# Decoder layer: mixer, cross-attention, top-4 mixture of experts, final norm

A Trainium2 kernel in raw Bass, and a series of changes to it. Each change is traced through the code, then its result is given.

Each engine runs its own program in one block, and semaphores alone order them. The matrix products and transposes up to the routing tables are jobs in a fixed `ORDER` over eight PSUM banks. PE raises `bank_full` when a job's bank is filled, and the ScalarE or VectorE reader raises `bank_free` when it has been emptied. The expert stage loops over at most `NBLK` blocks of 128 gathered rows: Pool gathers token rows into `xg`, PE runs the gate/up and down products against weights that SP streams in, ScalarE and VectorE apply the gated activation, and Pool scatters the weighted results with accumulation into `acc_d`. Buffers such as `nrm` and `hT` are reused between stages, so the counts on `gathered`, `added`, `y_ready`, `bias_ready` and similar semaphores keep old readers ahead of new writers.

## The inputs

The reference program's inputs, by name, type and shape:

~~~text
x: float32 [1, 512, 1024]
mem: float32 [1, 256, 1024]
norm_mix_g: float32 [1, 1024]
w_in: float32 [1, 1024, 2064]
w_pool: float32 [1, 4, 128, 128]
pool_scale: float32 [1, 512]
w_gate_up: float32 [1, 16, 256]
b_gate_up: float32 [1, 256]
gla_norm_g: float32 [1, 128]
w_out: float32 [1, 1024, 1024]
norm_xattn_g: float32 [1, 1024]
norm_mem_g: float32 [1, 1024]
w_xq: float32 [1, 1024, 1024]
w_xk: float32 [1, 1024, 1024]
w_xv: float32 [1, 1024, 1024]
w_xo: float32 [1, 1024, 1024]
norm_moe_g: float32 [1, 1024]
w_router: float32 [1, 1024, 32]
b_router: float32 [1, 32]
w_gu: float32 [1, 32, 1024, 2048]
b_gu: float32 [1, 32, 2048]
w_dn: float32 [1, 32, 1024, 1024]
b_dn: float32 [1, 32, 1024]
norm_final_g: float32 [1024]
~~~

## The kernel

This version passes the check below. Parts that the changes do not touch are left out, as marked.

~~~python
from contextlib import ExitStack
import concourse.bass as bass
from concourse import mybir
F32 = mybir.dt.float32
BF16 = mybir.dt.bfloat16
I32 = mybir.dt.int32
U32 = mybir.dt.uint32
ALU = mybir.AluOpType
ACT = mybir.ActivationFunctionType
AX = mybir.AxisListType
P = 128
EPS = 1e-6
WINDOWS = (2, 4, 8, 16)
PAD = 16
GATE_NORMALIZER = 16.0
SWIGLU_LIMIT = 7.0
SWIGLU_ALPHA = 1.702
CHUNK = 64
SUB = 32
NSUB = P // SUB
NCOL = P // SUB
def job_order():
# ... lines 23 to 34 left out
    o += [("o", h) for h in range(4)]
    o += [("V", m, n) for m in range(2) for n in range(2)]
    o += [("ss", h) for h in range(4)]
    o += [("x1", t, n) for t in range(4) for n in range(2)]
    o += [("h2t", t, h) for t in range(4) for h in range(2)]
    o += [("Q", f) for f in range(8)]
    o += [("sc", h, a) for h in range(4) for a in range(2)]
    o += [("pt", h, m) for h in range(4) for m in range(2)]
    o += [("O", h, c) for h in range(4) for c in range(2)]
    o += [("x2", t, n) for t in range(4) for n in range(2)]
    o += [("h3t", t, h) for t in range(4) for h in range(2)]
    o += [("lg",), ("rank",), ("tab",), ("meta",)]
    return o
ORDER = job_order()
JOB = {name: n for n, name in enumerate(ORDER)}
def decoder_layer(nc, a, out):
    T, D = a["x"].shape[1:]
    M = a["mem"].shape[1]
    E = a["w_gu"].shape[1]
    F = a["w_dn"].shape[2]
    TT, KD, KF, MT = T // P, D // P, F // P, M // P
    TOPK = 4
    MAX_EXTRA = T * TOPK // (P + 1)
    NBLK = E + MAX_EXTRA
    NB = NBLK + 1
    GK = 2
    NG = KD // GK
    FQ, DQ = F // NCOL, D // NCOL
    x_d = a["x"].rearrange("o (t p) d -> p (o t) d", p=P)
    mem_d = a["mem"].rearrange("o (t p) d -> p (o t) d", p=P)
    out_d = out.rearrange("o (t p) d -> p (o t) d", p=P)
    w_in_d = a["w_in"].rearrange("o (k p) n -> p (o k) n", p=P)
    wsq = {n: a[n].rearrange("o (k p) n -> p (o k) n", p=P) for n in ("w_out", "w_xq", "w_xk", "w_xv", "w_xo")}
    h3_d = nc.dram_tensor("h3_rows", (T, D), F32).ap()
    acc_d = nc.dram_tensor("acc_rows", (T * NCOL, DQ), F32).ap()
    acc_tok = acc_d.rearrange("(t p j) d -> p t (j d)", p=P, j=NCOL)
    h3_tok = h3_d.rearrange("(t p) d -> p t d", p=P)
    with ExitStack() as ctx:
        def sb(name, shape, dt=F32):
            return ctx.enter_context(nc.sbuf_tensor(name, shape, dt))
        def sem(name):
            return ctx.enter_context(nc.semaphore(name))
        W = sb("weights", [P, 3 * 8192])
        x_sb = sb("x_sb", [P, TT, D])
        nrm = sb("nrm", [P, 4096])
        hT = sb("hT", [P, KD, T])
        mixT = sb("mixT", [P, KD, T])
        qreg = sb("qreg", [P, 4096])
        KT = sb("KT", [P, KD, M])
        V = sb("V", [P, MT, D])
# ... lines 85 to 97 left out
        inv_cnt = sb("inv_cnt", [P, PAD])
        eps_c = sb("eps_c", [P, 1])
        pool_end = sb("pool_end", [1, 2])
        soft = sb("soft", [P, 4, 16])
        sel = sb("sel", [P, SUB], BF16)
        ctl = sb("ctl", [1, 2, 64], I32)
        cur_i = sb("cur_i", [P, 8], I32)
        cur_g = sb("cur_g", [P, 4])
        w_in_cols = a["w_in"].shape[2]
        assert w_in_cols == 2064
        R0, R1, R2 = W[:, 0:8192], W[:, 8192:16384], W[:, 16384:24576]
        w_u = R0[:, 0:4096].rearrange("p (k n) -> p k n", k=KD)
# ... lines 110 to 129 left out
        QT = qreg[:, :].rearrange("p (f n) -> p f n", f=8)
# ... lines 131 to 138 left out
        def rt(lo, n):
            return qreg[:, lo:lo + n]
# ... lines 141 to 174 left out
        b_all = hflat[:, 0:3072]
        assert NB == 48 and 2 * F + D == 3072
        xg = nrm[:, 0:1024]
        a_sb = nrm[:, 1024:2048].rearrange("p (s n) -> p s n", s=4)
        y_sb = nrm[:, 2048:3072].rearrange("p (s n) -> p s n", s=4)
        up_sb = nrm[:, 3072:4096].rearrange("p (s n) -> p s n", s=4)
        xT = hflat[:, 0:1024].rearrange("p (k n) -> p k n", k=8)
        aT = hflat[:, 1024:2048].rearrange("p (s c n) -> p s c n", s=4, c=2)
        gm_sb = hflat[:, 2048:3072].rearrange("p (s n) -> p s n", s=4)
        sg_sb = hflat[:, 3072:4096].rearrange("p (s n) -> p s n", s=4)
        wg = W[:, 0:16384].rearrange("p (k h n) -> p k h n", k=KD, h=2)
        wd = W[:, 16384:24576].rearrange("p (k n) -> p k n", k=KF)
        PS = [ctx.enter_context(nc.psum_tensor(f"bank{i}", [P, 512], F32)) for i in range(8)]
        bank_full = [sem(f"bank_full{i}") for i in range(8)]
        bank_free = [sem(f"bank_free{i}") for i in range(8)]
        x_in = [sem("x_in0"), sem("x_in1")]
        mem_in, small_in, g_in, consts = sem("mem_in"), sem("small_in"), sem("g_in"), sem("consts")
        w_landed = {n: sem(f"landed_{n}") for n in ("qk", "lr", "v", "u", "r", "w_xk", "w_xv", "w_out", "w_xq", "w_xo")}
        g_used = sem("g_used")
        sq_sum = sem("sq_sum")
        normed = sem("normed")
        gl = sem("gate_logs")
        gd = sem("gate_dve")
        kd_ready, pooled, states, osq_ready, mixed = sem("kd_ready"), sem("pooled"), sem("states"), sem("osq_ready"), sem("mixed")
        sig_ready = sem("sig_ready")
        maxed, exped, prob_ready = sem("maxed"), sem("exped"), sem("prob_ready")
        act_step, dve_step, pool_step = sem("act_step"), sem("dve_step"), sem("pool_step")
        h3_out, acc_out, ctl_in = sem("h3_out"), sem("acc_out"), sem("ctl_in")
        top_ready, gate_exp, mask_ready, vals_ready, vals_used = sem("top_ready"), sem("gate_exp"), sem("mask_ready"), sem("vals_ready"), sem("vals_used")
        tables_ready = sem("tables_ready")
        bias_in, bias_ready = sem("bias_in"), sem("bias_ready")
        gu_in = [sem(f"gu_in{g}") for g in range(NG)]
        dn_in = [sem(f"dn_in{g}") for g in range(NG)]
        gu_used, dn_used = sem("gu_used"), sem("dn_used")
        row_picked, sel_ready, gathered, xt_full, xT_ready = sem("row_picked"), sem("sel_ready"), sem("gathered"), sem("xt_full"), sem("xT_ready")
        gu_full, gate_min, sig_done, a_ready = sem("gu_full"), sem("gate_min"), sem("sig_done"), sem("a_ready")
        at_full, aT_ready, dn_full, y_ready, added = sem("at_full"), sem("aT_ready"), sem("dn_full"), sem("y_ready"), sem("added")
        moe_step = sem("moe_step")
        all_added, final_in, out_done = sem("all_added"), sem("final_in"), sem("out_done")
        block = ctx.enter_context(nc.Block())
        def full(eng, *job):
            n = JOB[job]
            eng.wait_ge(bank_full[n % 8], n // 8 + 1)
            return PS[n % 8]
        def freed(job):
            return bank_free[JOB[job] % 8]
        def evacuated(eng, *job):
            n = JOB[job]
            eng.wait_ge(bank_free[n % 8], n // 8 + 1)
        NORMS = [("x", t) for t in range(TT)] + [("mem", t) for t in range(MT)] + [("x1", t) for t in range(TT)] + \
                [("x2", t) for t in range(TT)] + [("out", t) for t in range(TT)]
        NORM = {n: i for i, n in enumerate(NORMS)}
        G_LOADS = ["norm_mix_g", "norm_mem_g", "norm_xattn_g", "norm_moe_g", "norm_final_g"]
        @block.sync
        def _(sp):
            def load_g(i):
                if i:
                    sp.wait_ge(g_used, i)
                src = a[G_LOADS[i]]
                src = src if i < 4 else src.rearrange("(o d) -> o d", o=1)
                sp.dma_start(gbc[:, :], src.to_broadcast([P, D])).then_inc(g_in, 16)
            sp.dma_start(x_sb[:, 0:2, :], x_d[:, 0:2, :]).then_inc(x_in[0], 16)
            load_g(0)
            sp.dma_start(w_lr, w_in_d[:, :, 1536:1552], allow_slow_non_contiguous=True).then_inc(w_landed["lr"], 16)
            sp.dma_start(x_sb[:, 2:4, :], x_d[:, 2:4, :]).then_inc(x_in[1], 16)
            sp.dma_start(w_qk, w_in_d[:, :, 512:1024]).then_inc(w_landed["qk"], 16)
            sp.dma_start(w_v, w_in_d[:, :, 1024:1536]).then_inc(w_landed["v"], 16)
# ... lines 242 to 273 left out
            sp.wait_ge(tables_ready, 1)
            blocks = sp.value_load(ctl[0:1, 1, 63:64], min_val=E, max_val=NBLK)
            with sp.Fori(1, NBLK) as b:
                with sp.If(b < blocks):
                    e = sp.value_load(ctl[0:1, 1, bass.ds(b, 1)], min_val=0, max_val=E - 1)
                    w_gu_e = a["w_gu"][0, bass.ds(e, 1)].rearrange("o (k p) n -> p (o k) n", p=P)
# ... lines 280 to 284 left out
                    for g in range(NG):
                        sp.wait_ge(dn_used, NG * b - NG + g + 1)
                        sp.dma_start(wd[:, GK * g:GK * g + GK, :],
                                     w_dn_e[:, GK * g:GK * g + GK, :]).then_inc(dn_in[g], 16)
            sp.wait_ge(all_added, 1)
            load_g(4)
            sp.dma_start(x_sb[:, :, :], acc_tok).then_inc(final_in, 16)
        @block.scalar
        def _(act):
            steps = [0]
            def step(ins):
                steps[0] += 1
                ins.then_inc(act_step, 1)
                act.wait_ge(act_step, steps[0])
# ... lines 299 to 308 left out
            def squares(name, t, src, dst):
                n = NORM[name, t]
                step(act.activation(dst, src, ACT.Square, scale=float(D) ** -0.5, accum_out=stat[:, 0, n:n + 1]))
                act.activation(stat[:, 1, n:n + 1], stat[:, 0, n:n + 1], ACT.Sqrt, bias=eps_c[:, 0:1]).then_inc(sq_sum, 1)
            def copy_bank(job, dst, src=None, **kw):
                ps = full(act, *job)
                act.activation(dst, ps[:, :] if src is None else src(ps), ACT.Copy, **kw).then_inc(freed(job), 1)
            act.wait_ge(consts, 4)
            for t in range(TT):
                act.wait_ge(x_in[t // 2], 16)
                squares("x", t, x_sb[:, t, :], nrm_t[:, t, :])
            for t in range(TT):
                copy_bank(("xt", t, 1), hT[:, 4:8, t * P:t * P + P], lambda ps: ps[:, :].rearrange("p (k n) -> p k n", k=4))
# ... lines 322 to 369 left out
            for m in range(2):
                copy_bank(("V", m, 1), V[:, m, 512:1024])
            for h in range(4):
                ps = full(act, "ss", h)
                if h:
                    act.wait_ge(mixed, h)
                act.activation(gc[:, 0, :], ps[:, :], ACT.Sqrt, bias=eps_c[:, 0:1]).then_inc(freed(("ss", h)), 1)
            for t in range(TT):
                evacuated(act, "x1", t, 0)
                evacuated(act, "x1", t, 1)
                if t == 0:
                    for m in range(2):
                        evacuated(act, "V", m, 1)
                    full(act, "V", 1, 1)
                    act.wait_ge(mixed, 4)
                squares("x1", t, x_sb[:, t, :], nrm_t[:, t, :])
            for t in range(TT):
                copy_bank(("h2t", t, 1), hT[:, 4:8, t * P:t * P + P], lambda ps: ps[:, :].rearrange("p (k n) -> p k n", k=4))
            for f in range(8):
                copy_bank(("Q", f), QT[:, f, :], scale=float(D // 4) ** -0.5)
            for h in range(4):
                for t in range(4):
                    act.wait_ge(maxed, 4 * h + 2 * (t // 2) + 2)
                    ps = full(act, "sc", h, t // 2)
                    if h == t == 0:
                        evacuated(act, "h2t", 3, 0)
                        evacuated(act, "h2t", 3, 1)
                    act.activation(prob[:, h, t, :], ps[:, (t % 2) * M:(t % 2) * M + M], ACT.Exp,
                                   bias=soft[:, 0, 4 * h + t:4 * h + t + 1],
                                   accum_out=soft[:, 1, 4 * h + t:4 * h + t + 1]).then_inc(exped, 1)
            for h in range(4):
                copy_bank(("pt", h, 1), pT[:, h, 1, :])
                copy_bank(("O", h, 1), mixT[:, 2 * h + 1, :])
            for t in range(TT):
                evacuated(act, "x2", t, 0)
                evacuated(act, "x2", t, 1)
                if t == 0:
                    for h in range(4):
                        for m in range(2):
                            evacuated(act, "pt", h, m)
                squares("x2", t, x_sb[:, t, :], nrm_t[:, t, :])
            act.wait_ge(bias_ready, 2)
            for t in range(TT):
                copy_bank(("h3t", t, 1), hT[:, 4:8, t * P:t * P + P], lambda ps: ps[:, :].rearrange("p (k n) -> p k n", k=4))
            act.wait_ge(top_ready, 1)
            for t in range(TT):
                act.activation(gate4[:, t, :], top8[:, t, 0:4], ACT.Exp, bias=gsum[:, t:t + 1],
                               accum_out=gsum[:, 4 + t:5 + t]).then_inc(gate_exp, 1)
            act.wait_ge(tables_ready, 1)
            blocks = act.value_load(ctl[0:1, 1, 63:64], min_val=E, max_val=NBLK)
            with act.Fori(0, NBLK) as b:
                with act.If(b < blocks):
                    act.wait_ge(xt_full, b + 1)
                    for i in range(2):
                        act.activation(xT[:, 4 * i:4 * i + 4, :], PS[i][:, :].rearrange("p (k n) -> p k n", k=4),
                                       ACT.Copy).then_inc(xT_ready, 1)
                    for i in range(2):
                        act.wait_ge(gate_min, 2 * b + i + 1)
                        act.activation(sg_sb[:, 2 * i:2 * i + 2, :], gm_sb[:, 2 * i:2 * i + 2, :], ACT.Sigmoid,
                                       scale=SWIGLU_ALPHA).then_inc(sig_done, 1)
                    for s in range(NSUB):
                        act.wait_ge(at_full, NSUB * b + s + 1)
                        act.activation(aT[:, s, :, :].rearrange("p c n -> p (c n)"), PS[4 + s][:, 0:256],
                                       ACT.Copy).then_inc(aT_ready, 1)
            for t in range(TT):
                act.wait_ge(final_in, 16)
                squares("out", t, x_sb[:, t, :], nrm_t[:, t, :])
            for t in range(TT):
                act.wait_ge(normed, NORM["out", t] + 1)
# ... lines 439 to 441 left out
        def _(pe):
            def bank(*job):
                n = JOB[job]
                if n >= 8:
                    pe.wait_ge(bank_free[n % 8], n // 8)
                return PS[n % 8]
            def fills(job):
                return bank_full[JOB[job] % 8]
            def turn(job, src, width=P):
                ps = bank(*job)
                for i in range(4):
                    last = pe.transpose(ps[:, i * P:(i + 1) * P], src(i), ident[:, :])
                last.then_inc(fills(job), 1)
            def product(job, lhsT, rhs, n, width=512, rows=P, finish=True):
                ps = bank(*job)
                for k in range(n):
                    last = pe.matmul(ps[0:rows, 0:width], lhsT(k), rhs(k), start=(k == 0), stop=(k == n - 1))
                return last.then_inc(fills(job), 1)
# ... lines 460 to 627 left out
            def rows_turn(b):
                pe.wait_ge(gathered, 16 * b + 16)
                for i in range(8):
                    last = pe.transpose(PS[i // 4][:, (i % 4) * P:(i % 4 + 1) * P], xg[:, i * P:(i + 1) * P], ident[:, :])
                last.then_inc(xt_full, 1)
            pe.wait_ge(tables_ready, 1)
            pe.wait_ge(bias_ready, 2)
            blocks = pe.value_load(ctl[0:1, 1, 63:64], min_val=E, max_val=NBLK)
            rows_turn(0)
            with pe.Fori(0, NBLK) as b:
                with pe.If(b < blocks):
                    n_sub = pe.value_load(ctl[0:1, 0, bass.ds(b, 1)], min_val=0, max_val=NSUB)
                    pe.wait_ge(xT_ready, 2 * b + 2)
                    pe.wait_ge(sel_ready, b + 1)
                    def gate_up(s, g):
                        for j in range(NCOL):
                            ps = PS[s][SUB * j:SUB * (j + 1), :].rearrange("p (h n) -> p h n", h=2)
                            if g == 0:
                                pe.matmul(ps, sel[:, :], bias3[:, 0:2 * F].rearrange("p (h n) -> p h n", h=2)[:, :, j * FQ:(j + 1) * FQ],
                                          start=True, stop=False)
                        for k in range(GK * g, GK * g + GK):
                            for j in range(NCOL):
                                ps = PS[s][SUB * j:SUB * (j + 1), :].rearrange("p (h n) -> p h n", h=2)
                                last = pe.matmul(ps, xT[:, k, SUB * s:SUB * (s + 1)], wg[:, k, :, j * FQ:(j + 1) * FQ],
                                                 start=False, stop=(k == KD - 1))
                        return last
                    def down(s, g):
                        if g == 0:
                            for j in range(NCOL):
                                pe.matmul(PS[4 + s][SUB * j:SUB * (j + 1), 0:DQ], sel[:, :],
                                          bias3[:, 2 * F + j * DQ:2 * F + (j + 1) * DQ], start=True, stop=False)
                        for k in range(GK * g, GK * g + GK):
                            for j in range(NCOL):
                                last = pe.matmul(PS[4 + s][SUB * j:SUB * (j + 1), 0:DQ],
                                                 aT[:, s, k % 2, SUB * (k // 2):SUB * (k // 2 + 1)],
                                                 wd[:, k, j * DQ:(j + 1) * DQ], start=False, stop=(k == KF - 1))
                        return last
                    for g in range(NG):
                        pe.wait_ge(gu_in[g], 16 * b + 16)
                        for s in range(NSUB - 1, 0, -1):
                            with pe.If(n_sub > s):
                                gate_up(s, g)
                        gate_up(0, g).then_inc(gu_used, 1)
                    for s in range(NSUB):
                        pe.wait_ge(a_ready, 2 * b + s // 2 + 1)
                        pe.wait_ge(y_ready, NSUB * b)
                        for c in range(2):
                            last = pe.transpose(PS[4 + s][:, c * P:(c + 1) * P], a_sb[:, s, c * P:(c + 1) * P], ident[:, :])
                        last.then_inc(at_full, 1)
                    with pe.If(b + 1 < blocks):
                        rows_turn(b + 1)
                    pe.wait_ge(aT_ready, NSUB * b + NSUB)
                    for g in range(NG):
                        pe.wait_ge(dn_in[g], 16 * b + 16)
                        for s in range(NSUB - 1, 0, -1):
                            with pe.If(n_sub > s):
                                down(s, g)
                        down(0, g).then_inc(dn_used, 1)
        @block.vector
        def _(dve):
            steps = [0]
            def step(ins):
                steps[0] += 1
                ins.then_inc(dve_step, 1)
                dve.wait_ge(dve_step, steps[0])
            def norm(name, t, src, g):
                n = NORM[name, t]
                dve.wait_ge(sq_sum, n + 1)
                dve.wait_ge(g_in, 16 * (g + 1))
                step(dve.reciprocal(stat[:, 2, n:n + 1], stat[:, 1, n:n + 1]))
                return dve.scalar_tensor_tensor(out=nrm_t[:, t, :], in0=src, scalar=stat[:, 2, n:n + 1], in1=gbc[:, :],
                                                op0=ALU.mult, op1=ALU.mult).then_inc(normed, 1)
            def copy_bank(job, dst, src=None):
                ps = full(dve, *job)
                dve.tensor_copy(dst, ps[:, :] if src is None else src(ps)).then_inc(freed(job), 1)
            def gains_used(n):
                dve.wait_ge(normed, n)
                dve.engine_nop().then_inc(g_used, 1)
            step(dve.memset(pool_s[:, :, 0:PAD], 0.0))
            step(dve.memset(u_sb[:, :, 0:PAD], 0.0))
            for t in range(TT):
                norm("x", t, x_sb[:, t, :], 0)
            gains_used(TT)
            for t in range(TT):
# ... lines 712 to 721 left out
            for p in range(2):
# ... lines 723 to 729 left out
                dve.wait_ge(gd, 2 * p + 2)
                dve.engine_nop().then_inc(freed(("gate", p)), 1)
            keep = pool_s[:, 0, PAD:PAD + T]
            step(dve.memset(keep, 1.0))
# ... lines 734 to 758 left out
            for p in range(2):
                even, odd = full(dve, "ds", p, 0), full(dve, "ds", p, 1)
                step(dve.memset(S_prev[:, p, 0, :], 0.0))
                for c in range(7):
                    src = (even, odd)[c % 2][:, (c // 2) * P:(c // 2 + 1) * P]
                    step(dve.scalar_tensor_tensor(out=S_prev[:, p, c + 1, :], in0=S_prev[:, p, c, :],
                                                  scalar=soft[:, 2 + p, c:c + 1], in1=src, op0=ALU.mult, op1=ALU.add))
                dve.engine_nop().then_inc(freed(("ds", p, 0)), 1)
                dve.engine_nop().then_inc(freed(("ds", p, 1)), 1)
                dve.engine_nop().then_inc(states, 1)
            for h in range(4):
                ps = full(dve, "att", h)
# ... lines 771 to 806 left out
            def residual(job, t, n):
                ps = full(dve, *job)
                dve.tensor_tensor(x_sb[:, t, n * 512:(n + 1) * 512], x_sb[:, t, n * 512:(n + 1) * 512], ps[:, :],
                                  ALU.add).then_inc(freed(job), 1)
            for t in range(TT):
                for n in range(2):
                    residual(("x1", t, n), t, n)
            for t in range(TT):
                norm("x1", t, x_sb[:, t, :], 2)
            gains_used(2 * TT + MT)
            for t in range(TT):
                copy_bank(("h2t", t, 0), hT[:, 0:4, t * P:t * P + P], lambda ps: ps[:, :].rearrange("p (k n) -> p k n", k=4))
            for h in range(4):
                for t in range(4):
                    ps = full(dve, "sc", h, t // 2)
                    dve.tensor_reduce(soft[:, 0, 4 * h + t:4 * h + t + 1], ps[:, (t % 2) * M:(t % 2) * M + M], AX.X, ALU.max,
                                      negate=True).then_inc(maxed, 1)
                for t in range(4):
                    i = 4 * h + t
                    dve.wait_ge(exped, i + 1)
                    step(dve.reciprocal(soft[:, 2, i:i + 1], soft[:, 1, i:i + 1]))
                    dve.tensor_scalar(prob[:, h, t, :], prob[:, h, t, :], soft[:, 2, i:i + 1], None, ALU.mult).then_inc(prob_ready, 1)
                    if t % 2:
                        dve.engine_nop().then_inc(freed(("sc", h, t // 2)), 1)
            for h in range(4):
                copy_bank(("pt", h, 0), pT[:, h, 0, :])
                copy_bank(("O", h, 0), mixT[:, 2 * h, :])
            dve.wait_ge(bias_in, 16 * 6)
            step(dve.tensor_copy(bias3[0:32, :], b_all[0:32, :]))
            step(dve.tensor_copy(bias3[32:64, :], b_all[32:64, :]))
            step(dve.tensor_tensor(b_all[32:64, :], b_all[32:64, :], bias3[32:64, :], ALU.subtract))
            step(dve.tensor_copy(bias3[32:64, :], b_all[32:64, :]))
            dve.engine_nop().then_inc(bias_ready, 1)
            for t in range(TT):
                for n in range(2):
                    residual(("x2", t, n), t, n)
            for t in range(TT):
                norm("x2", t, x_sb[:, t, :], 3)
            gains_used(3 * TT + MT)
            dve.wait_ge(bias_ready, 2)
            for t in range(TT):
                copy_bank(("h3t", t, 0), hT[:, 0:4, t * P:t * P + P], lambda ps: ps[:, :].rearrange("p (k n) -> p k n", k=4))
            ps = full(dve, "lg")
            dve.wait_ge(consts, 5)
            for t in range(TT):
                step(dve.tensor_tensor(logits[:, t, :], ps[:, t * E:(t + 1) * E], b_rt[:, :], ALU.add))
                step(dve.max(top8[:, t, :], logits[:, t, :]))
                step(dve.max_index(idx8[:, t, :], top8[:, t, :], logits[:, t, :]))
                step(dve.tensor_scalar(gsum[:, t:t + 1], top8[:, t, 0:1], -1.0, None, ALU.mult))
            dve.engine_nop().then_inc(top_ready, 1)
            dve.tensor_copy(idxf, idx8[:, :, 0:4]).then_inc(freed(("lg",)), 1)
            evacuated(dve, "lg")
            for k in range(4):
                for t in range(TT):
                    step(dve.tensor_scalar(oh[:, k, t, :], iota_e[:, :], idxf[:, t, k:k + 1], None, ALU.is_equal))
            step(dve.tensor_tensor(maskf, oh[:, 0], oh[:, 1], ALU.add))
            step(dve.tensor_tensor(maskf, maskf, oh[:, 2], ALU.add))
            step(dve.tensor_tensor(maskf, maskf, oh[:, 3], ALU.add))
            dve.tensor_copy(maskb, maskf).then_inc(mask_ready, 1)
            dve.wait_ge(gate_exp, TT)
            step(dve.reciprocal(gsum[:, 4:8], gsum[:, 4:8]))
            for t in range(TT):
# ... lines 869 to 901 left out
            step(dve.tensor_scalar(nsubf[:, 0:E], cnt, 0.0, None, ALU.is_gt))
            for i in range(1, NSUB):
                step(dve.scalar_tensor_tensor(out=nsubf[:, 0:E], in0=cnt, scalar=float(i * SUB), in1=nsubf[:, 0:E], op0=ALU.is_gt, op1=ALU.add))
            step(dve.memset(nsubf[:, E:NB], float(NSUB)))
            step(dve.tensor_copy(ebc[:, 0:E], iota_e[:, :]))
            for i in range(NB - E):
# ... lines 908 to 913 left out
            dve.wait_ge(vals_used, 4 * TT)
            ps = PS[JOB["tab",] % 8]
            dve.tensor_copy(tabv.rearrange("p c b -> p (c b)"), ps[:, 0:2 * NB]).then_inc(vals_ready, 1)
            dve.wait_ge(vals_ready, 4 * TT + 1)
            dve.tensor_scalar(gidx, tabv[:, 0, :], -1.0, 0.0, ALU.add, ALU.max).then_inc(freed(("tab",)), 1)
            evacuated(dve, "tab")
            ps = full(dve, "meta")
            dve.tensor_copy(meta.rearrange("p s c b -> p (s c b)"), ps[:, 0:8 * NB]).then_inc(freed(("meta",)), 1)
            evacuated(dve, "meta")
            for s in range(NSUB):
                row = meta[:, s, 0, :]
                step(dve.tensor_scalar(nsubf[:, 0:NB], row, 0.0, 16384.0, ALU.is_equal, ALU.mult))
                step(dve.scalar_tensor_tensor(out=row, in0=row, scalar=float(NCOL), in1=nsubf[:, 0:NB], op0=ALU.mult, op1=ALU.add))
                step(dve.tensor_scalar(row, row, jcol[:, 0:1], None, ALU.add))
            dve.engine_nop().then_inc(tables_ready, 1)
            blocks = dve.value_load(ctl[0:1, 1, 63:64], min_val=E, max_val=NBLK)
            def pick_row(b):
                dve.tensor_scalar(cur_i[:, 0:1], gidx[:, bass.ds(b, 1)], 0.0, None, ALU.add).then_inc(row_picked, 1)
            def pick_bias(b):
                dve.tensor_scalar(sel[:, :], ebc[:, bass.ds(b, 1)].to_broadcast([P, SUB]), row_e[:, 0:1], None,
                                  ALU.is_equal).then_inc(sel_ready, 1)
            PER = 2 + 2 + 2 * NSUB
            pick_row(0)
            pick_bias(0)
            with dve.Fori(0, NBLK) as b:
                with dve.If(b < blocks):
                    base = b * PER
                    dve.wait_ge(gathered, 16 * b + 16)
                    pick_row(b + 1)
                    dve.wait_ge(gu_used, NG * b + NG)
                    for i in range(2):
                        for s in (2 * i, 2 * i + 1):
                            last = dve.tensor_scalar(gm_sb[:, s, :], PS[s][:, 0:FQ], SWIGLU_LIMIT, None, ALU.min)
                        last.then_inc(gate_min, 1)
                        for s in (2 * i, 2 * i + 1):
                            last = dve.tensor_scalar(up_sb[:, s, :], PS[s][:, FQ:2 * FQ], SWIGLU_LIMIT, -SWIGLU_LIMIT, ALU.min, ALU.max)
                        last.then_inc(moe_step, 1)
                    for i in range(2):
                        h = slice(2 * i, 2 * i + 2)
                        dve.wait_ge(moe_step, base + 2)
                        dve.wait_ge(gate_min, 2 * b + 2)
                        dve.scalar_tensor_tensor(out=up_sb[:, h, :], in0=up_sb[:, h, :], scalar=1.0, in1=gm_sb[:, h, :],
                                                 op0=ALU.add, op1=ALU.mult).then_inc(moe_step, 1)
                    for i in range(2):
                        h = slice(2 * i, 2 * i + 2)
                        dve.wait_ge(moe_step, base + 3 + i)
                        dve.wait_ge(sig_done, 2 * b + i + 1)
                        dve.tensor_tensor(a_sb[:, h, :], up_sb[:, h, :], sg_sb[:, h, :], ALU.mult).then_inc(a_ready, 1)
                    dve.wait_ge(added, 16 * NSUB * b)
                    for s in range(NSUB):
                        dve.tensor_scalar(cur_i[:, 4 + s:5 + s], meta[:, s, 0, bass.ds(b, 1)], 0.0, None, ALU.add).then_inc(moe_step, 1)
                        dve.tensor_scalar(cur_g[:, s:s + 1], meta[:, s, 1, bass.ds(b, 1)], 0.0, None, ALU.add).then_inc(moe_step, 1)
                    dve.wait_ge(moe_step, base + PER)
                    dve.wait_ge(dn_used, NG * b + NG)
                    pick_bias(b + 1)
                    for s in range(NSUB):
                        dve.tensor_scalar(y_sb[:, s, :], PS[4 + s][:, 0:DQ], cur_g[:, s:s + 1], None, ALU.mult).then_inc(y_ready, 1)
            for t in range(TT):
                norm("out", t, x_sb[:, t, :], 4)
        @block.gpsimd
        def _(pool):
            steps = [0]
            def step(ins, s=pool_step):
                steps[0] += 1
                ins.then_inc(pool_step, 1)
                pool.wait_ge(pool_step, steps[0])
            step(pool.memset(ident[:, :], 0.0))
            pool.affine_select(out=ident[:, :], in_=ident[:, :], compare_op=ALU.not_equal, fill=1.0, base=0,
                               pattern=[[-1, P]], channel_multiplier=1).then_inc(consts, 1)
            step(pool.memset(eps_c[:, :], EPS))
            step(pool.memset(ones[:, :], 1.0 / P))
            step(pool.memset(ones_b[:, :], 1.0))
# ... lines 986 to 1006 left out
            step(pool.memset(spread.rearrange("p s q -> p (s q)"), 0.0))
            for s in range(NSUB):
                part = spread[:, s, :].rearrange("p (j r) -> p j r", j=4)
                step(pool.affine_select(out=part, in_=part, compare_op=ALU.not_equal, fill=1.0, base=-SUB * s,
                                        pattern=[[0, 4], [-1, SUB]], channel_multiplier=1))
            pool.nop().then_inc(consts, 1)
            for h in range(4):
                for c in range(2):
                    evacuated(pool, "O", h, c)
            for i in range(3):
                q = slice(32 * i, 32 * i + 32)
                pool.dma_start(b_all[q, 0:2 * F], a["b_gu"][0]).then_inc(bias_in, 16)
                pool.dma_start(b_all[q, 2 * F:2 * F + D], a["b_dn"][0]).then_inc(bias_in, 16)
            step(pool.memset(bias3[96:128, :], 0.0))
            pool.wait_ge(bias_in, 16 * 6)
            q = slice(64, 96)
            step(pool.tensor_copy(bias3[q, :], b_all[q, :]))
            for i in range(2):
                step(pool.tensor_tensor(b_all[q, :], b_all[q, :], bias3[q, :], ALU.subtract))
                step(pool.tensor_copy(bias3[q, :], b_all[q, :]))
            pool.nop().then_inc(bias_ready, 1)
            for t in range(TT):
                pool.wait_ge(normed, NORM["x2", t] + 1)
                pool.dma_start(h3_tok[:, t, :], nrm_t[:, t, :]).then_inc(h3_out, 16)
                pool.dma_start(acc_tok[:, t, :], x_sb[:, t, :]).then_inc(acc_out, 16)
            pool.wait_ge(h3_out, 16 * TT)
            pool.wait_ge(acc_out, 16 * TT)
            gathered_end, added_end = pool.alloc_register("gathered_end"), pool.alloc_register("added_end")
            pool.reg_mov(gathered_end, 16)
            pool.reg_mov(added_end, 0)
            def gather():
                pool.indirect_dma_start(xg, None, h3_d, bass.IndirectOffsetOnAxis(ap=cur_i[:, 0:1], axis=0)).then_inc(gathered, 16)
            pool.wait_ge(tables_ready, 1)
            blocks = pool.value_load(ctl[0:1, 1, 63:64], min_val=E, max_val=NBLK)
            pool.wait_ge(row_picked, 1)
            gather()
            with pool.Fori(0, NBLK) as b:
                with pool.If(b < blocks):
                    pool.wait_ge(row_picked, b + 2)
                    pool.wait_ge(xt_full, b + 1)
                    pool.reg_add(gathered_end, gathered_end, 16)
                    gather()
                    pool.wait_ge(y_ready, NSUB * b + NSUB)
                    pool.wait_ge(added, 16 * NSUB * b)
                    pool.reg_add(added_end, added_end, 16 * NSUB)
                    for s in range(NSUB):
                        pool.indirect_dma_start(acc_d, bass.IndirectOffsetOnAxis(ap=cur_i[:, 4 + s:5 + s], axis=0), y_sb[:, s, :], None,
                                                bounds_check=T * NCOL - 1, oob_is_err=False, compute_op=ALU.add).then_inc(added, 16)
            gathered_all, added_all = pool.snap(gathered_end), pool.snap(added_end)
            pool.wait_ge(gathered, gathered_all)
            pool.tensor_tensor(pool_end[0:1, 0:1], eps_c[0:1, 0:1], eps_c[0:1, 0:1], ALU.add)
            pool.wait_ge(added, added_all)
            pool.tensor_tensor(pool_end[0:1, 1:2], eps_c[0:1, 0:1], eps_c[0:1, 0:1], ALU.add).then_inc(all_added, 1)
_INS = ["x", "mem", "norm_mix_g", "w_in", "w_pool", "pool_scale", "w_gate_up", "b_gate_up", "gla_norm_g", "w_out",
        "norm_xattn_g", "norm_mem_g", "w_xq", "w_xk", "w_xv", "w_xo", "norm_moe_g", "w_router", "b_router",
        "w_gu", "b_gu", "w_dn", "b_dn", "norm_final_g"]
def kernel(**inputs):
    import numpy as _np
    import concourse.bacc as _bacc
    from concourse import mybir as _mybir
    from concourse.bass_utils import run_bass_kernel_spmd as _run
    nc = _bacc.Bacc("TRN2", target_bir_lowering=False, num_devices=1)
    arrays, aps = {}, {}
    for name in _INS:
        arr = _np.ascontiguousarray(inputs[name])
        arrays[f"in_{name}"] = arr
        aps[name] = nc.dram_tensor(f"in_{name}", arr.shape, _mybir.dt.from_np(arr.dtype), kind="ExternalInput").ap()
    out = nc.dram_tensor("out_0", inputs["x"].shape, _mybir.dt.float32, kind="ExternalOutput").ap()
    decoder_layer(nc, aps, out)
    r = _run(nc, [arrays], core_ids=[0])
    return r.results[0]["out_0"]
~~~

## The check

Each version is built for the chip and then run in the instruction-level simulator with its race detector on. The run must end, and the outputs must be finite and agree with the reference within bounds. A version can fail by a data race (a PSUM bank conflict among them), a semaphore race, a deadlock, NaN or inf, wrong values, a read of memory that it has not written, or a refusal by the build. The simulator fills memory that was never written with NaN and refuses most reads of bytes that still belong to an earlier tile.

## Change 1, to the kernel above

~~~diff
--- before.py
+++ after.py
@@ -199,7 +199,7 @@
         sig_ready = sem("sig_ready")
         maxed, exped, prob_ready = sem("maxed"), sem("exped"), sem("prob_ready")
         act_step, dve_step, pool_step = sem("act_step"), sem("dve_step"), sem("pool_step")
-        h3_out, acc_out, ctl_in = sem("h3_out"), sem("acc_out"), sem("ctl_in")
+        h3_out = sem("h3_out")
         top_ready, gate_exp, mask_ready, vals_ready, vals_used = sem("top_ready"), sem("gate_exp"), sem("mask_ready"), sem("vals_ready"), sem("vals_used")
         tables_ready = sem("tables_ready")
         bias_in, bias_ready = sem("bias_in"), sem("bias_ready")
@@ -670,7 +670,7 @@
                         gate_up(0, g).then_inc(gu_used, 1)
                     for s in range(NSUB):
                         pe.wait_ge(a_ready, 2 * b + s // 2 + 1)
-                        pe.wait_ge(y_ready, NSUB * b)
+                        pe.wait_ge(y_ready, NSUB * b + NSUB)
                         for c in range(2):
                             last = pe.transpose(PS[4 + s][:, c * P:(c + 1) * P], a_sb[:, s, c * P:(c + 1) * P], ident[:, :])
                         last.then_inc(at_full, 1)
@@ -933,6 +933,8 @@
                 dve.tensor_scalar(sel[:, :], ebc[:, bass.ds(b, 1)].to_broadcast([P, SUB]), row_e[:, 0:1], None,
                                   ALU.is_equal).then_inc(sel_ready, 1)
             PER = 2 + 2 + 2 * NSUB
+            for s in range(NSUB):
+                dve.engine_nop().then_inc(y_ready, 1)
             pick_row(0)
             pick_bias(0)
             with dve.Fori(0, NBLK) as b:
@@ -959,7 +961,7 @@
                         dve.wait_ge(moe_step, base + 3 + i)
                         dve.wait_ge(sig_done, 2 * b + i + 1)
                         dve.tensor_tensor(a_sb[:, h, :], up_sb[:, h, :], sg_sb[:, h, :], ALU.mult).then_inc(a_ready, 1)
-                    dve.wait_ge(added, 16 * NSUB * b)
+                    dve.wait_ge(added, 16 * NSUB * b + 16 * TT)
                     for s in range(NSUB):
                         dve.tensor_scalar(cur_i[:, 4 + s:5 + s], meta[:, s, 0, bass.ds(b, 1)], 0.0, None, ALU.add).then_inc(moe_step, 1)
                         dve.tensor_scalar(cur_g[:, s:s + 1], meta[:, s, 1, bass.ds(b, 1)], 0.0, None, ALU.add).then_inc(moe_step, 1)
@@ -1028,12 +1030,12 @@
             for t in range(TT):
                 pool.wait_ge(normed, NORM["x2", t] + 1)
                 pool.dma_start(h3_tok[:, t, :], nrm_t[:, t, :]).then_inc(h3_out, 16)
-                pool.dma_start(acc_tok[:, t, :], x_sb[:, t, :]).then_inc(acc_out, 16)
+                pool.dma_start(acc_tok[:, t, :], x_sb[:, t, :]).then_inc(added, 16)
             pool.wait_ge(h3_out, 16 * TT)
-            pool.wait_ge(acc_out, 16 * TT)
+            pool.wait_ge(added, 16 * TT)
             gathered_end, added_end = pool.alloc_register("gathered_end"), pool.alloc_register("added_end")
             pool.reg_mov(gathered_end, 16)
-            pool.reg_mov(added_end, 0)
+            pool.reg_mov(added_end, 16 * TT)
             def gather():
                 pool.indirect_dma_start(xg, None, h3_d, bass.IndirectOffsetOnAxis(ap=cur_i[:, 0:1], axis=0)).then_inc(gathered, 16)
             pool.wait_ge(tables_ready, 1)
@@ -1046,8 +1048,8 @@
                     pool.wait_ge(xt_full, b + 1)
                     pool.reg_add(gathered_end, gathered_end, 16)
                     gather()
-                    pool.wait_ge(y_ready, NSUB * b + NSUB)
-                    pool.wait_ge(added, 16 * NSUB * b)
+                    pool.wait_ge(y_ready, NSUB * b + 2 * NSUB)
+                    pool.wait_ge(added, 16 * NSUB * b + 16 * TT)
                     pool.reg_add(added_end, added_end, 16 * NSUB)
                     for s in range(NSUB):
                         pool.indirect_dma_start(acc_d, bass.IndirectOffsetOnAxis(ap=cur_i[:, 4 + s:5 + s], axis=0), y_sb[:, s, :], None,
~~~

The change raises `y_ready` by `NSUB` before the block loop, counts the `acc_tok` stores on `added`, shifts the printed waits, and drops `acc_out` and `ctl_in`. Two things are to be checked: whether every wait on `y_ready` counts the early increments exactly once, and whether every wait on `added`, the one through `added_end` included, counts the `16 * TT` from the stores.

Four `engine_nop` increments stand before the block loop, and each block adds four more, one per `y_sb` write. PE waits for `NSUB * b + NSUB`, the early four plus the 4b of blocks 0 to b - 1, so each `PS[4 + s]` has been evacuated before its transposes. At block 0 the early four suffice, and VectorE posts them before it enters the loop. Pool waits for `NSUB * b + 2 * NSUB`, the early four plus 4(b + 1), so block b's own four `y_sb` writes are included.

The `TT` stores add `16 * TT` to `added`, and Pool waits for all of it before the loop. Each block's four scatters add 64. VectorE and Pool both wait for `16 * NSUB * b + 16 * TT`, the stores plus b whole blocks, before `cur_i[:, 4 + s:5 + s]` and `y_sb` are rewritten and before the next accumulation into `acc_d`. At block 0 the stores alone meet that count. `added_end` starts at `16 * TT` and gains 64 per block, so the closing wait equals the total posted.

Verdict: it passes the check.

Result: the version passed the check.

## Change 2, to the kernel above

~~~diff
--- before.py
+++ after.py
@@ -1028,12 +1028,12 @@
             for t in range(TT):
                 pool.wait_ge(normed, NORM["x2", t] + 1)
                 pool.dma_start(h3_tok[:, t, :], nrm_t[:, t, :]).then_inc(h3_out, 16)
-                pool.dma_start(acc_tok[:, t, :], x_sb[:, t, :]).then_inc(acc_out, 16)
+                pool.dma_start(acc_tok[:, t, :], x_sb[:, t, :]).then_inc(added, 16)
             pool.wait_ge(h3_out, 16 * TT)
-            pool.wait_ge(acc_out, 16 * TT)
+            pool.wait_ge(added, 16 * TT)
             gathered_end, added_end = pool.alloc_register("gathered_end"), pool.alloc_register("added_end")
             pool.reg_mov(gathered_end, 16)
-            pool.reg_mov(added_end, 0)
+            pool.reg_mov(added_end, 16 * TT)
             def gather():
                 pool.indirect_dma_start(xg, None, h3_d, bass.IndirectOffsetOnAxis(ap=cur_i[:, 0:1], axis=0)).then_inc(gathered, 16)
             pool.wait_ge(tables_ready, 1)
~~~

The change counts the `acc_tok` stores on `added` instead of `acc_out` and starts `added_end` at `16 * TT`. Two things are to be checked: whether Pool's `added` wait in the loop keeps one block's accumulating scatters into `acc_d` apart from the previous block's, and whether the Vector engine's `added` wait holds its writes of `cur_i` and `y_sb` until earlier scatters have finished.

`x_sb` is loaded as tiles 0:2 and 2:4, so `TT` is 4 and the stores put 64 on `added` before the loop. Pool's loop wait is still `16 * NSUB * b`: at block 1 it asks for 64, which the stores alone supply. Block 1's accumulations into `acc_d` are thus not held behind block 0's. The Trainium skill, "DMA: Bandwidth & Descriptors", says nothing holds the bytes between an accumulate's read and its write, so additions to a shared row can be lost. Those scatters, however, first wait for `y_ready` 8, and VectorE rewrites `cur_i` before it posts that count.

VectorE's wait at block 1 is also 64, so it too passes on the stores. Block 0's first scatter reads `cur_i[:, 4:5]` as its offsets, and its completion takes `added` from 64 to 80. The `gathered` 32 that VectorE awaited belongs to a gather issued before that scatter; `gu_used`, `gate_min` and `sig_done` come from compute. VectorE's write of `cur_i[:, 4:5]` is therefore unordered with the scatter's read, and the race is met there.

Verdict: it fails with a data race.

Result: the version failed with a data race.

~~~text
RaceCondition: Single-core race (core 0)
WRITE(cur_i) without proper synchronization with prior op READ(cur_i) that updates added to 80, but this WRITE only waited on added >= 64.
Prior Instruction I-3439 :  PL DMACopy out=[dt.float32@acc_rows_set:[[256, 2048], [1, 256]]] in=[dt.float32@nrm_set+2048:[[4096, 128], [1, 256]], dt.int32@cur_i_set+4:[[8, 128], [1, 1]], R[Pool_val_2047_3437]] queue=qPoolDynamic mode=Copy oob_is_err=False cce_op=AluOpType.add single_packet=False ant_dge_precooked=False  update:S[added]+=16
[cut]
~~~

## Change 3, to the kernel above

~~~diff
--- before.py
+++ after.py
@@ -389,7 +389,7 @@
                 copy_bank(("Q", f), QT[:, f, :], scale=float(D // 4) ** -0.5)
             for h in range(4):
                 for t in range(4):
-                    act.wait_ge(maxed, 4 * h + 2 * (t // 2) + 2)
+                    act.wait_ge(maxed, 4 * h + t + 1)
                     ps = full(act, "sc", h, t // 2)
                     if h == t == 0:
                         evacuated(act, "h2t", 3, 0)
@@ -408,7 +408,6 @@
                         for m in range(2):
                             evacuated(act, "pt", h, m)
                 squares("x2", t, x_sb[:, t, :], nrm_t[:, t, :])
-            act.wait_ge(bias_ready, 2)
             for t in range(TT):
                 copy_bank(("h3t", t, 1), hT[:, 4:8, t * P:t * P + P], lambda ps: ps[:, :].rearrange("p (k n) -> p k n", k=4))
             act.wait_ge(top_ready, 1)
~~~

The change makes each `ACT.Exp` wait for its own `maxed` count instead of its pair's, and removes ScalarE's `bias_ready` wait before the `h3t` copies. Two things are to be checked: whether `ACT.Exp` and `tensor_reduce` stay apart in a shared `sc` bank, and whether all work on `b_all` is complete before ScalarE writes `hT[:, 4:8]`.

For each `h`, VectorE issues four `tensor_reduce` instructions, each adding 1 to `maxed`, and waits on `exped` only after all four. Those for t = 0 and t = 1 read the two `M`-column halves of one bank, job `("sc", h, 0)`. At h = t = 0 ScalarE now waits for `maxed` 1, so the first reduce alone releases `ACT.Exp`. Its `evacuated` waits count `h2t` copies, which precede the reduces. `ACT.Exp` then reads the lower half on 128 partitions with nothing ordering it against the t = 1 reduce of the upper half. The Trainium skill, "PSUM — Partial Sum Buffer", counts two engines reading one bank and quadrant as a collision even at disjoint columns, and colliding reads return wrong data.

`b_all` is `hflat[:, 0:3072]`, so its columns from 2048 on lie inside `hT[:, 4:8]`. Pool's steps on rows 64 to 95 end in a `bias_ready` increment that ScalarE no longer awaits before overwriting them. That is a second fault, met later because the `sc` loop precedes the `h3t` copies in ScalarE's program. The shared `sc` bank breaks first.

Verdict: it fails with a data race.

Result: the version failed with a data race.

~~~text
PsumBankConflict: PSUM bank conflict (core 0): Activation READ(bank5) and the earlier DVE READ(bank5) both use PSUM bank 5, partitions 0-31, and nothing orders them: the earlier instruction is DVE instruction #163 and engine Activation is only synchronized with DVE instructions through #162. Two engines may not access one 2048-byte PSUM bank within the same 32-partition quadrant at the same time, reads included and whether or not their bytes overlap (here partitions 0-127 on DVE and 0-127 on Activation): the bank is one single-ported RAM per partition and the hardware does not arbitrate. On trn2 the NEFF runs to completion and NRT reports TRAINIUM_NC_ERROR_TYPE_PSUM_COLLISION (NRT_EXEC_COMPLETED_WITH_ERR, code 1004), a colliding read can return corrupted data and a colliding Activation or DVE write is mostly dropped; measured for every pairing of a PE write, an Activation read or write and a DVE read or write in one block, clean across quadrants and across banks. Order the two with a semaphore wait, or put them on different banks. (neuron-cc's scheduler fences such pairs, in a pass concourse does not run; Tile serializes the accesses to each PSUM bank.)
[cut]
~~~

## Change 4, to the kernel above

~~~diff
--- before.py
+++ after.py
@@ -843,7 +843,6 @@
             for t in range(TT):
                 norm("x2", t, x_sb[:, t, :], 3)
             gains_used(3 * TT + MT)
-            dve.wait_ge(bias_ready, 2)
             for t in range(TT):
                 copy_bank(("h3t", t, 0), hT[:, 0:4, t * P:t * P + P], lambda ps: ps[:, :].rearrange("p (k n) -> p k n", k=4))
             ps = full(dve, "lg")
~~~

The change removes the Vector engine's wait for `bias_ready` to reach 2 before its `h3t` copies into `hT[:, 0:4]`. Two things are to be checked: whether PE still waits for both `bias_ready` increments before it reads `bias3`, and whether Pool's steps on `b_all[q, :]` for rows 64 to 95 are complete before `copy_bank` writes `hT`.

PE executes `pe.wait_ge(bias_ready, 2)` before `rows_turn(0)` and the block loop. One increment is VectorE's `engine_nop` after its steps on `bias3[32:64, :]`; the other is Pool's `nop` after its last step on rows 64 to 95. The matmuls that read `bias3` are inside the loop, so PE still follows both.

Pool's five steps, three `tensor_copy` and two `tensor_tensor`, read or rewrite `b_all[q, :]`, which is 3072 columns of `hflat` on rows 64 to 95. VectorE's `copy_bank(("h3t", t, 0), ...)` writes `hT[:, 0:4]`, the first 2048 of those columns, on all 128 partitions. Its `dve.wait_ge(bias_in, 16 * 6)` follows the loads of `b_all`, the same event that lets Pool begin, and says nothing of Pool's steps. The `norm("x2", ...)` calls wait on `sq_sum`, which ScalarE raises before its own `bias_ready` wait, and `full` counts PE's transposes. Pool's final `tensor_copy` out of `b_all` is therefore unordered with VectorE's first write to `hT`: a data race on `hT`.

Verdict: it fails with a data race.

Result: the version failed with a data race.

~~~text
RaceCondition: Single-core race (core 0)
WRITE(hT) without proper synchronization with prior op READ(hT) which is Pool instruction #61, but this WRITE is only synchronized with Pool instructions through #49.
Prior Instruction I-3377 :  PL TensorCopy wait:S[pool_step]>=46 out=[dt.bfloat16@KT_set+262144:[[4096, 32], [1, 3072]]] in=[dt.float32@hT_set+262144:[[4096, 32], [1, 3072]]]  update:S[pool_step]++1
Current Instruction I-2634 : DVE TensorCopy wait:S[bank_full5]>=15 out=[dt.float32@hT_set:[[4096, 128], [512, 4], [1, 128]]] in=[dt.float32@bank5_set:[[512, 128], [1, 512]]]  update:S[bank_free5]++1
~~~
